# Tail of the expert phase: the last pair's scatter split around the final down product onto other PSUM banks, and the final norm's square sums taken per half tile as the adds land

A Trainium2 kernel in raw Bass, reviewed for correctness before it was run.

## The reference

~~~python
import jax, jax.numpy as jnp
from jax import lax
import numpy as np
D_MODEL = 1024
BATCH = 1
SEQ = 256
DEPTH = 1
DEC_BATCH = 8
DEC_SEQ = 16
PAST_LEN = 512
CHUNK = 64
EPS = 1e-6
DN_HEADS = 4
DN_HEAD_DIM = 128
DN_WIDTH = DN_HEADS * DN_HEAD_DIM
DN_CONV = 4
SC_WIDTH = 256
SC_CONV = 3
MEM_LEN = 256
MEM_HEADS = 4
MEM_HEAD_DIM = 64
MEM_WIDTH = MEM_HEADS * MEM_HEAD_DIM
MIX_WIDTH = DN_WIDTH + SC_WIDTH + MEM_WIDTH
N_BRANCH = 3
IN_WIDTH = 4 * DN_WIDTH + 2 * DN_HEADS + 3 * SC_WIDTH + MEM_WIDTH + N_BRANCH * D_MODEL
N_EXPERTS = 32
TOP_K = 4
D_FF = D_MODEL
SWIGLU_ALPHA = 1.702
SWIGLU_LIMIT = 7.0
kernel_name = 'hybrid_deltanet_shortconv_mem_moe_stream_step'
def rmsnorm(x, w):
    xf = x.astype(jnp.float32)
    y = xf * lax.rsqrt(jnp.mean(xf * xf, axis=-1, keepdims=True) + EPS)
    return (y * w.astype(jnp.float32)).astype(x.dtype)
def l2norm(x):
    xf = x.astype(jnp.float32)
    return xf * lax.rsqrt(jnp.sum(xf * xf, axis=-1, keepdims=True) + EPS)
def causal_conv(x, buf, w):
    width, t = w.shape[0], x.shape[1]
    xp = jnp.concatenate([buf.astype(x.dtype), x], axis=1)
    y = w[0] * xp[:, 0:t]
    for j in range(1, width):
        y = y + w[j] * xp[:, j:j + t]
    return y.astype(x.dtype), xp[:, t:]
def gated_delta_chunked(q, k, v, g, beta, s0):
    b, t, h, dk = q.shape
    dv = v.shape[-1]
    L = CHUNK if t % CHUNK == 0 else t
    n = t // L
    def blocks(a):
        a = a.astype(jnp.float32).reshape((b, n, L, h) + a.shape[3:])
        return jnp.moveaxis(a, (1, 3), (0, 2))
    qc, kc, vc = blocks(q), blocks(k), blocks(v)
    gc, bc = blocks(g), blocks(beta)
    cum = jnp.cumsum(gc, axis=-1)
    causal = jnp.tril(jnp.ones((L, L), dtype=bool))
    strict = jnp.tril(jnp.ones((L, L), dtype=bool), -1)
    diff = cum[..., :, None] - cum[..., None, :]
    decay = jnp.where(causal, jnp.exp(jnp.where(causal, diff, 0.0)), 0.0)
    kk = jnp.einsum('nbhik,nbhjk->nbhij', kc, kc)
    a_mat = jnp.where(strict, decay * kk, 0.0) * bc[..., :, None]
    t_mat = a_mat + jnp.eye(L, dtype=jnp.float32)
    rhs = jnp.concatenate([bc[..., None] * vc, (bc * jnp.exp(cum))[..., None] * kc], axis=-1)
    sol = lax.linalg.triangular_solve(t_mat, rhs, left_side=True, lower=True, unit_diagonal=True)
    w_v, w_k = sol[..., :dv], sol[..., dv:]
    qk = jnp.einsum('nbhik,nbhjk->nbhij', qc, kc) * decay
    q_dec = jnp.exp(cum)[..., None] * qc
    k_dec = jnp.exp(cum[..., -1:] - cum)[..., None] * kc
    c_dec = jnp.exp(cum[..., -1])
    def step(s, xs):
        w_v_c, w_k_c, qk_c, q_c, k_c, d_c = xs
        u = w_v_c - jnp.einsum('bhlk,bhkv->bhlv', w_k_c, s)
        o = jnp.einsum('bhlk,bhkv->bhlv', q_c, s) + jnp.einsum('bhij,bhjv->bhiv', qk_c, u)
        s = d_c[..., None, None] * s + jnp.einsum('bhlk,bhlv->bhkv', k_c, u)
        return s, o
    s_final, o = lax.scan(step, s0.astype(jnp.float32), (w_v, w_k, qk, q_dec, k_dec, c_dec))
    o = jnp.moveaxis(o, (0, 2), (1, 3)).reshape(b, t, h, dv)
    return o, s_final
def split_in(proj):
    sizes = [DN_WIDTH, DN_WIDTH, DN_WIDTH, DN_HEADS, DN_HEADS, DN_WIDTH,
             SC_WIDTH, SC_WIDTH, SC_WIDTH, MEM_WIDTH, D_MODEL, D_MODEL, D_MODEL]
    offs = [int(o) for o in np.cumsum(sizes)[:-1]]
    return jnp.split(proj, offs, axis=-1)
def memory_kv(mem, mem_norm_w, w_mem_kv):
    b, m, _ = mem.shape
    kv = rmsnorm(mem, mem_norm_w) @ w_mem_kv
    mk, mv = jnp.split(kv, 2, axis=-1)
    return (mk.reshape(b, m, MEM_HEADS, MEM_HEAD_DIM), mv.reshape(b, m, MEM_HEADS, MEM_HEAD_DIM))
def mem_attend(q, mk, mv):
    s = jnp.einsum('bthd,bmhd->bhtm', q.astype(jnp.float32), mk.astype(jnp.float32)) * (MEM_HEAD_DIM ** -0.5)
    p = jax.nn.softmax(s, axis=-1)
    return jnp.einsum('bhtm,bmhd->bthd', p, mv.astype(jnp.float32)).astype(q.dtype)
def moe(x, w_router, b_router, w_gate, b_gate, w_up, b_up, w_down, b_down):
    bsz, t, d = x.shape
    n_tok = bsz * t
    xf = x.reshape(n_tok, d)
    logits = xf.astype(jnp.float32) @ w_router.astype(jnp.float32) + b_router.astype(jnp.float32)
    top_val, top_idx = lax.top_k(logits, TOP_K)
    gate = jax.nn.softmax(top_val, axis=-1)
    nk = n_tok * TOP_K
    flat_e = top_idx.reshape(nk)
    flat_tok = jnp.repeat(jnp.arange(n_tok, dtype=jnp.int32), TOP_K)
    order = jnp.argsort(flat_e)
    se, stok, sgate = flat_e[order], flat_tok[order], gate.reshape(nk)[order]
    blk = max(8, min(128, nk // N_EXPERTS))
    n_blocks = -(-nk // blk) + N_EXPERTS
    counts = jnp.bincount(flat_e, length=N_EXPERTS)
    pcounts = (counts + blk - 1) // blk * blk
    starts = jnp.cumsum(counts) - counts
    pends = jnp.cumsum(pcounts)
    pstarts = pends - pcounts
    dest = pstarts[se] + jnp.arange(nk, dtype=jnp.int32) - starts[se]
    rows = jnp.full((n_blocks * blk,), n_tok, dtype=jnp.int32).at[dest].set(stok)
    xpad = jnp.concatenate([xf, jnp.zeros((1, d), xf.dtype)], axis=0)
    xb = xpad[rows].reshape(n_blocks, blk, d)
    block_e = jnp.minimum(jnp.searchsorted(pends, jnp.arange(n_blocks, dtype=jnp.int32) * blk, side='right'), N_EXPERTS - 1)
    def expert_block(args):
        xblk, e = args
        gl = jnp.minimum(xblk @ w_gate[e] + b_gate[e], SWIGLU_LIMIT)
        ul = jnp.clip(xblk @ w_up[e] + b_up[e], -SWIGLU_LIMIT, SWIGLU_LIMIT)
        return ((ul + 1.0) * (gl * jax.nn.sigmoid(SWIGLU_ALPHA * gl))) @ w_down[e] + b_down[e]
    yb = lax.map(expert_block, (xb, block_e)).reshape(n_blocks * blk, d)
    pair = yb[dest] * sgate[:, None].astype(yb.dtype)
    out = jax.ops.segment_sum(pair, stok, num_segments=n_tok)
    return out.reshape(bsz, t, d).astype(x.dtype)
def trunk_layer(x, dn_conv_buf, dn_state, sc_conv_buf, mem_k, mem_v, p):
    b, t, _ = x.shape
    xn = rmsnorm(x, p['norm1_w'])
    proj = xn @ p['w_in']
    (q, k, v, a_logit, b_logit, dn_gate, sc_b, sc_c, sc_h, mq, g_dn, g_sc, g_mem) = split_in(proj)
    qkv, new_dn_conv = causal_conv(jnp.concatenate([q, k, v], axis=-1), dn_conv_buf, p['dn_conv_w'])
    q, k, v = jnp.split(jax.nn.silu(qkv), 3, axis=-1)
    q = l2norm(q.reshape(b, t, DN_HEADS, DN_HEAD_DIM)) * (DN_HEAD_DIM ** -0.5)
    k = l2norm(k.reshape(b, t, DN_HEADS, DN_HEAD_DIM))
    v = v.reshape(b, t, DN_HEADS, DN_HEAD_DIM)
    beta = jax.nn.sigmoid(b_logit.astype(jnp.float32))
    g = -jnp.exp(p['dn_A_log'].astype(jnp.float32)) * jax.nn.softplus(a_logit.astype(jnp.float32) + p['dn_dt_bias'].astype(jnp.float32))
    o, new_dn_state = gated_delta_chunked(q, k, v, g, beta, dn_state)
    o = o * lax.rsqrt(jnp.mean(o * o, axis=-1, keepdims=True) + EPS) * p['dn_norm_w'].astype(jnp.float32)
    o = o * jax.nn.silu(dn_gate.reshape(b, t, DN_HEADS, DN_HEAD_DIM).astype(jnp.float32))
    y_dn = o.reshape(b, t, DN_WIDTH).astype(x.dtype)
    conv_out, new_sc_conv = causal_conv(sc_c * sc_h, sc_conv_buf, p['sc_conv_w'])
    y_sc = sc_b * conv_out
    y_mem = mem_attend(mq.reshape(b, t, MEM_HEADS, MEM_HEAD_DIM), mem_k, mem_v).reshape(b, t, MEM_WIDTH)
    w_br = p['w_br']
    merged = (jax.nn.sigmoid(g_dn) * (y_dn @ w_br[:DN_WIDTH])
              + jax.nn.sigmoid(g_sc) * (y_sc @ w_br[DN_WIDTH:DN_WIDTH + SC_WIDTH])
              + jax.nn.sigmoid(g_mem) * (y_mem @ w_br[DN_WIDTH + SC_WIDTH:]))
    h = x + (merged @ p['w_o']).astype(x.dtype)
    h = h + moe(rmsnorm(h, p['norm2_w']), p['w_router'], p['b_router'], p['w_gate'], p['b_gate'],
                p['w_up'], p['b_up'], p['w_down'], p['b_down'])
    return h, new_dn_conv, new_dn_state.astype(x.dtype), new_sc_conv
def setup_inputs(seed: int = 0) -> dict:
    key = jax.random.key(seed)
    ks = jax.random.split(key, 32)
    f32 = jnp.float32
    def nrm(kk, shape, scale):
        return jax.random.normal(kk, shape, f32) * scale
    def gain(kk, shape):
        return 1.0 + 0.02 * jax.random.normal(kk, shape, f32)
    return {
        'x_prompt': nrm(ks[0], (BATCH, SEQ, D_MODEL), 1.0),
        'x_sample': nrm(ks[1], (DEC_BATCH, DEC_SEQ, D_MODEL), 1.0),
        'mem_prompt': nrm(ks[2], (BATCH, MEM_LEN, D_MODEL), 1.0),
        'state_dn': nrm(ks[3], (DEPTH, DEC_BATCH, DN_HEADS, DN_HEAD_DIM, DN_HEAD_DIM), 0.1),
        'state_dn_conv': nrm(ks[4], (DEPTH, DEC_BATCH, DN_CONV - 1, 3 * DN_WIDTH), 1.0),
        'state_sc_conv': nrm(ks[5], (DEPTH, DEC_BATCH, SC_CONV - 1, SC_WIDTH), 1.0),
        'cache_mem_k': nrm(ks[6], (DEPTH, DEC_BATCH, MEM_LEN, MEM_HEADS, MEM_HEAD_DIM), 1.0),
        'cache_mem_v': nrm(ks[7], (DEPTH, DEC_BATCH, MEM_LEN, MEM_HEADS, MEM_HEAD_DIM), 1.0),
        'w_in': nrm(ks[8], (DEPTH, D_MODEL, IN_WIDTH), D_MODEL ** -0.5),
        'dn_conv_w': nrm(ks[9], (DEPTH, DN_CONV, 3 * DN_WIDTH), DN_CONV ** -0.5),
        'dn_A_log': jnp.log(jax.random.uniform(ks[10], (DEPTH, DN_HEADS), f32, 1.0, 16.0)),
        'dn_dt_bias': jax.random.uniform(ks[11], (DEPTH, DN_HEADS), f32, -6.0, -3.0),
        'dn_norm_w': gain(ks[12], (DEPTH, DN_HEAD_DIM)),
        'sc_conv_w': nrm(ks[13], (DEPTH, SC_CONV, SC_WIDTH), SC_CONV ** -0.5),
        'mem_norm_w': gain(ks[14], (DEPTH, D_MODEL)),
        'w_mem_kv': nrm(ks[15], (DEPTH, D_MODEL, 2 * MEM_WIDTH), D_MODEL ** -0.5),
        'w_br': nrm(ks[16], (DEPTH, MIX_WIDTH, D_MODEL), MIX_WIDTH ** -0.5),
        'w_o': nrm(ks[17], (DEPTH, D_MODEL, D_MODEL), D_MODEL ** -0.5),
        'norm1_w': gain(ks[18], (DEPTH, D_MODEL)),
        'norm2_w': gain(ks[19], (DEPTH, D_MODEL)),
        'w_router': nrm(ks[20], (DEPTH, D_MODEL, N_EXPERTS), D_MODEL ** -0.5),
        'b_router': nrm(ks[21], (DEPTH, N_EXPERTS), 0.01),
        'w_gate': nrm(ks[22], (DEPTH, N_EXPERTS, D_MODEL, D_FF), D_MODEL ** -0.5),
        'b_gate': nrm(ks[23], (DEPTH, N_EXPERTS, D_FF), 0.01),
        'w_up': nrm(ks[24], (DEPTH, N_EXPERTS, D_MODEL, D_FF), D_MODEL ** -0.5),
        'b_up': nrm(ks[25], (DEPTH, N_EXPERTS, D_FF), 0.01),
        'w_down': nrm(ks[26], (DEPTH, N_EXPERTS, D_FF, D_MODEL), D_FF ** -0.5),
        'b_down': nrm(ks[27], (DEPTH, N_EXPERTS, D_MODEL), 0.01),
        'final_norm_w': gain(ks[28], (D_MODEL,)),
    }
def reference(x_prompt, x_sample, mem_prompt, state_dn, state_dn_conv, state_sc_conv, cache_mem_k, cache_mem_v,
              w_in, dn_conv_w, dn_A_log, dn_dt_bias, dn_norm_w, sc_conv_w, mem_norm_w, w_mem_kv, w_br, w_o,
              norm1_w, norm2_w, w_router, b_router, w_gate, b_gate, w_up, b_up, w_down, b_down, final_norm_w):
    hp, hs = x_prompt, x_sample
    bp = x_prompt.shape[0]
    p_dn, p_dnc, p_scc, p_mk, p_mv = [], [], [], [], []
    s_dn, s_dnc, s_scc = [], [], []
    for l in range(DEPTH):
        p = {'w_in': w_in[l], 'dn_conv_w': dn_conv_w[l], 'dn_A_log': dn_A_log[l], 'dn_dt_bias': dn_dt_bias[l],
             'dn_norm_w': dn_norm_w[l], 'sc_conv_w': sc_conv_w[l], 'w_br': w_br[l], 'w_o': w_o[l],
             'norm1_w': norm1_w[l], 'norm2_w': norm2_w[l], 'w_router': w_router[l], 'b_router': b_router[l],
             'w_gate': w_gate[l], 'b_gate': b_gate[l], 'w_up': w_up[l], 'b_up': b_up[l],
             'w_down': w_down[l], 'b_down': b_down[l]}
        mk, mv = memory_kv(mem_prompt, mem_norm_w[l], w_mem_kv[l])
        hp, dnc, dns, scc = trunk_layer(
            hp, jnp.zeros((bp, DN_CONV - 1, 3 * DN_WIDTH), hp.dtype),
            jnp.zeros((bp, DN_HEADS, DN_HEAD_DIM, DN_HEAD_DIM), jnp.float32),
            jnp.zeros((bp, SC_CONV - 1, SC_WIDTH), hp.dtype), mk, mv, p)
        p_dn.append(dns); p_dnc.append(dnc); p_scc.append(scc); p_mk.append(mk); p_mv.append(mv)
        hs, dnc2, dns2, scc2 = trunk_layer(hs, state_dn_conv[l], state_dn[l], state_sc_conv[l],
                                           cache_mem_k[l], cache_mem_v[l], p)
        s_dn.append(dns2); s_dnc.append(dnc2); s_scc.append(scc2)
    y_prompt = rmsnorm(hp, final_norm_w)
    y_sample = rmsnorm(hs, final_norm_w)
    return (y_prompt, y_sample, jnp.stack(p_dn), jnp.stack(p_dnc), jnp.stack(p_scc), jnp.stack(p_mk), jnp.stack(p_mv),
            jnp.stack(s_dn), jnp.stack(s_dnc), jnp.stack(s_scc))
_drawn_inputs = setup_inputs
def setup_inputs(seed=0):
    import zlib
    import numpy as np
    out = dict(_drawn_inputs(seed))
    spreads = {}
    factors = {'mem_norm_w': 2.884, 'b_gate': 8.0, 'b_up': 8.0, 'b_down': 8.0, 'final_norm_w': 2.736}
    for name, (base, spread) in spreads.items():
        noise = np.random.default_rng([zlib.crc32(name.encode()), seed]).standard_normal(out[name].shape)
        drawn = base * np.exp(spread * noise) if base else spread * noise
        out[name] = __import__('jax').numpy.asarray(drawn.astype(out[name].dtype))
    for name, factor in factors.items():
        out[name] = (out[name] * factor).astype(out[name].dtype)
    return out
~~~

## The kernel before

This version passed the check below.

Parts that the change does not touch are left out, as marked.

~~~python
from contextlib import ExitStack
import concourse.bass as bass
import numpy as np
from concourse import mybir
P = 128
F32 = mybir.dt.float32
I32 = mybir.dt.int32
ALU = mybir.AluOpType
ACT = mybir.ActivationFunctionType
AX = mybir.AxisListType
EPS = 1e-6
HEADS = 4
CAP = 64
LIMIT = 7.0
ALPHA = 1.702
LEVELS = (1, 2, 4, 8, 16, 32)
CONST_COLS = {}
_at = 0
for _name, _n in (
    ("ident", P), ("ones", P), ("upto_prompt", P), ("upto_sample", P), ("block_prompt", P), ("block_sample", P),
    ("before", P), *((f"level{s}", 64) for s in LEVELS), ("upto64_prompt", 64), ("upto64_sample", 64), ("ident64", 64),
    ("seq4", 4), ("slots2", 2 * CAP), ("rounds", 24),
# ... lines 23 to 25 left out
CONST_WIDTH = _at
# ... lines 27 to 49 left out
def build(nc, A):
    D = A["x_prompt"].shape[2]
    KT8 = D // P
    E = A["w_router"].shape[2]
    TILES = 3
    TOK = TILES * P
    NSEQ = A["x_sample"].shape[0]
    LS = A["x_sample"].shape[1]
    MAX_OVER = TOK * 4 // CAP
    NQKV = 12
    LP = 3 + 256
    WP = LP + NSEQ * (3 + LS)
    SP2 = 2 + 256
    WS = SP2 + NSEQ * (2 + LS)
    TRUNK_PIECES = 17
    TRUNK_SLOT = (0, 1, 2, 3, 0, 1, 2, 0, 1, 2, 1, 2, 1, 2, 0, 4, 5)
    BR_SIDE, BR_DELTA, GATE_PIECES, OUT_PIECES = 7, 14, (8, 9, 10, 11, 12, 13), (15, 16)
    ctx = ExitStack()
    with ctx:
        def sb(name, shape, dt=F32):
            return ctx.enter_context(nc.sbuf_tensor("sb_" + name, shape, dt))
        def sem(name):
            return ctx.enter_context(nc.semaphore("s_" + name))
# ... lines 73 to 77 left out
        def lay(name, shape, dt=F32, over=None, skip=0):
            words = int(np.prod(shape[1:]))
            words = (words + 7) // 8 * 8
            if over is None:
                at[name] = cursor[0]
                cursor[0] += words
                assert cursor[0] <= slab_words, (name, cursor[0])
            else:
                at[name] = at[over] + skip
            return nc.alloc_sbuf_tensor_at("sb_" + name, shape, dt, offset=slab_at + 4 * at[name])
# ... lines 88 to 107 left out
        small = lay("small", [P, 256])
        over = lay("over", [1, 1 + MAX_OVER], I32)
        pos = lay("pos", [P, 3, E], over="scor")
        gate = lay("gate", [P, 3, E], over="mq", skip=256)
        shift = lay("shift", [P, MAX_OVER], over="mq", skip=384 + 256)
        biases = lay("biases", [P, 2, E, KT8], over="cw")
        assert at["cw"] + 512 <= at["scor"]
# ... lines 115 to 119 left out
        hg = lay("hg", [P, 512], over="rq", skip=2048)
        sg = lay("sg", [P, 512], over="rq", skip=2560)
        hidT = lay("hidT", [P, 4, 2, CAP], over="rq", skip=3072)
        y_sb = lay("y_sb", [P, 2, 512], over="rq", skip=3584)
        assert at["rq"] + 4608 <= at["dg"]
        pgT = lay("pgT", [P, 2, TOK], over="r1")
        onehot = lay("onehot", [P, 3, 2, CAP], over="r1", skip=768)
        pg = lay("pg", [P, 2, 3, 2 * CAP], over="r1", skip=1152)
# ... lines 128 to 131 left out
        ps = ctx.enter_context(nc.psum_tensor("ps", [P, 8 * 512], F32))
# ... lines 133 to 162 left out
        PJ_WAB, PJ_MEM, PJ_MQ, PJ_SC, PJ_GATE, PJ = 12, 13, 15, 17, 23, 27
        def pj_bank(q):
            return q % 4 if q < PJ_SC else 1 + q % 3
        PJ_BEFORE = [max([p + 1 for p in range(q) if pj_bank(p) == pj_bank(q)], default=0) for q in range(PJ)]
        kc = rd[:, 0:4096].rearrange("p (s m n) -> p s m n", s=NSEQ, m=2)
# ... lines 168 to 191 left out
        LEVEL_TILES = [(n, t) for n in range(1, len(LEVELS)) for t in range(TILES) if n < (4 if t == 2 else 6)]
        LEVEL_AT = {nt: k for k, nt in enumerate(LEVEL_TILES)}
        def levels_of(n):
            return [t for t in range(TILES) if (n, t) in LEVEL_AT]
        GROUPS = 24
        SIDE = 16
# ... lines 198 to 201 left out
        def group_start(k):
            return 10 * k if k <= SIDE else 10 * SIDE + 12 * (k - SIDE)
        def fill_bank(m):
            return 1 + m % 3
        FILLS = [("pre", 0, 4), ("pre", 1, 6), ("pre", 2, 4), ("pre", 3, 6), ("pre", 4, 4), ("pre", 5, 6), ("F", 0, 2)]
# ... lines 207 to 212 left out
        UNITS = {}
        for _name, _n, _units in FILLS:
            UNITS[_name, _n] = _units + (list(UNITS.values())[-1] if UNITS else 0)
        ALL_UNITS = group_start(GROUPS)
        assert UNITS["sp", 3] <= 10 * SIDE
        x2 = xn[:, :].rearrange("p (a t n) -> p a t n", a=3, t=KT8)
        x2T = r1[:, 0:3072].rearrange("p (t n) -> p t n", t=KT8)
        w2b = r1[:, 3072:4096]
        wr = mq[:, 0, 0:256].rearrange("p (t e) -> p t e", t=KT8)
        tables = r1[:, 4096:4800]
        br = tables[:, 0:E]
        lg = tables[:, 32:128].rearrange("p (a e) -> p a e", a=3)
        rt = [tables[:, 128 + 96 * k:224 + 96 * k].rearrange("p (a e) -> p a e", a=3) for k in range(6)]
        gT = gates_t[0:E, :]
        bd = down_bias[0:E, :]
        SLOTS = (3, 1, 2, 0, 4, 5, 6, 7)
        def slot(q):
            s = SLOTS[q % 8]
            return ring[:, s, :] if s < 6 else ring2[:, s - 6, :]
        def order(kind, n):
            return {"gate": 6 * n - (2 if n else 0), "up": 6 * n + 2, "down": 6 * n + (6 if n < E - 1 else 4)}[kind]
        MATS = ("gate", "up", "down")
        PIECES = 6 * E
        def acc_banks(r, a):
            if r == E // 2:
                return ((6, 7), (2, 5), (0, 1))[a]
            return ((6, 7), (2, 5), (6, 7))[a]
        names = """init cst n1_in mem_in rows_in vec_in wab_in kc_in vc_in st_in rout_in bdn_in fw_in
            ss mean rt5 xs xtr xT cwtr cwT pj pjev conv silu co cotr cor kv_out corout bias_in
            sq nsum nadd nsqrt norm
            ktr kT qm sc soft pexp pn ptr pT pv ym
            gates gcum cum gex gbr cumb ddif dexp kk kke tok toke dready fin fcp yready yc gready lv zero qds wkt nwk u uev
            oready otok otr oev osum onorm osqrt snew st_upd um yd st_all
            ab abx abl abg
            gp gz gsig mrg wo hadd ss2 rt2 x2 x2tr x2T lgm lgx sel posm gtr gT overx
            P xg xe gev gtn gbd hg sgm gm ugv utn ubd ucl hf pgtr pgtev yev acc accrd used
            fss frt fo fout out""".split()
        assert len(set(names)) == len(names)
        S = {n: sem(n) for n in names}
        x_in = [sem(f"x_in{k}") for k in range(TILES)]
        loaded = [sem(f"loaded{k}") for k in range(6)]
        piece_in = [sem(f"piece_in{k}") for k in range(8)]
        vlink, olink = sem("vlink"), sem("olink")
        block = ctx.enter_context(nc.Block())
        win = A["w_in"][0].rearrange("(p t) n -> p t n", t=KT8)
        wbr = A["w_br"][0].rearrange("(k p) n -> p k n", p=P)
        wo = A["w_o"][0].rearrange("(k p) n -> p k n", p=P)
        gcol = 3080
        trunk = [win[:, :, c:c + 512] for c in (0, 512, 1024)]
        trunk += [A["w_mem_kv"][0].rearrange("(p t) n -> p t n", t=KT8)]
        trunk += [win[:, :, c:c + 512] for c in (2568, 2056, 1544)]
        trunk += [wbr[:, 4:8, :]]
        trunk += [win[:, :, gcol + 1024 * b + 512 * half:gcol + 1024 * b + 512 * half + 512] for half in range(2) for b in (1, 2)]
        trunk += [win[:, :, gcol + 512 * half:gcol + 512 * half + 512] for half in range(2)]
        trunk += [wbr[:, 0:4, :]]
# ... lines 268 to 277 left out
        def _(sp_):
            dma = sp_.dma_start
            def through(n):
# ... lines 281 to 286 left out
                elif n == BR_DELTA:
                    sp_.wait_ge(S["gz"], GROUPS)
                else:
                    sp_.wait_ge(S["wo"], 3 * (n - 14))
            def trunk_piece(n):
                slot = TRUNK_SLOT[n]
                before = [m for m in range(n) if TRUNK_SLOT[m] == slot]
                if before:
                    through(before[-1])
                wide = ring[:, slot, :].rearrange("p (k n) -> p k n", k=4) if n in (BR_SIDE, BR_DELTA) else piece(slot)
                dma(wide, trunk[n]).then_inc(loaded[slot], 16)
            for t in range(2):
# ... lines 299 to 375 left out
            matrix("up", 1)
            sp_.wait_ge(S["accrd"], 6)
            dma(fw[:, :], A["final_norm_w"].partition_broadcast(P)).then_inc(S["fw_in"], 16)
            for n in range(1, E - 1):
# ... lines 380 to 382 left out
            matrix("down", E - 1)
            sp_.wait_ge(S["overx"], 1)
            n_over = sp_.value_load(over[0:1, 0:1], min_val=0, max_val=MAX_OVER)
            with sp_.If(n_over > 0):
                with sp_.Fori(0, MAX_OVER) as i:
                    with sp_.If(n_over > i):
                        expert = sp_.value_load(over[0:1, bass.ds(i + 1, 1)], min_val=0, max_val=E - 1)
                        sp_.wait_ge(S["used"], 6 * i + PIECES)
                        for c, kind in enumerate(MATS):
                            half(kind, expert, 0, 2 * c)
                            half(kind, expert, 1, 2 * c + 1)
            for t in range(TILES):
                sp_.wait_ge(S["fo"], t + 1)
                dma(yp[t] if t < 2 else ys, outb[:, t, :]).then_inc(S["fout"], 16)
            sp_.wait_ge(S["fout"], 48)
            sp_.wait_ge(S["out"], 64)
            sp_.wait_ge(S["kv_out"], 32)
# ... lines 400 to 404 left out
        HALVES = (slice(0, 64), slice(64, 128))
# ... lines 406 to 410 left out
        def _(pe):
# ... lines 412 to 414 left out
            def tokens_turned(t):
                pe.wait_ge(S["xs"], t + 1)
                src = xs[:, t, :] if t < 3 else xs_mem[:, t - 3, :]
                b = 2 * t if t < 3 else 4 + 2 * (t - 3)
                for k in range(KT8):
                    last = tr(bank(b + k // 4)[:, (k % 4) * P:(k % 4 + 1) * P], src[:, k::KT8])
# ... lines 421 to 482 left out
            def keys_turned(i):
# ... lines 484 to 486 left out
                for b in range(2):
                    for m in range(2):
                        src = kc[:, s, m, b * P:(b + 1) * P] if s < 8 else kvp[:, m, b * P:(b + 1) * P]
                        last = tr(bank((0, 6, 7)[i % 3])[:, (2 * b + m) * P:(2 * b + m + 1) * P], src)
                last.then_inc(S["ktr"], 1)
# ... lines 492 to 623 left out
            def key_products(t):
                if t:
                    pe.wait_ge(S["kke"], t)
                for hh in range(HEADS):
                    for q in range(2):
                        for j, rows in enumerate(HALVES):
                            own = slice(t * P + 64 * j, t * P + 64 * j + 64)
                            last = mm(bank(7)[rows, 256 * q + hh * 64:256 * q + hh * 64 + 64], qkv[:, 4 + hh, own],
                                      qkv[:, hh if q else 4 + hh, own], start=True, stop=True)
                last.then_inc(S["kk"], 1)
            def token_major(t):
# ... lines 635 to 670 left out
            for n in range(1, len(LEVELS)):
                for t in levels_of(n):
                    k = LEVEL_AT[n, t]
                    if n == 1:
                        pe.wait_ge(S["fcp"], t + 1)
                    else:
                        pe.wait_ge(S["lv"], LEVEL_AT[n - 1, t] + 1)
                    if k >= 2:
# ... lines 679 to 857 left out
                for c in range(4):
                    last = tr(bank(3)[:, c * P:(c + 1) * P], g_sb[:, c::4])
                last.then_inc(S["gtn"], 1)
            def up_turned(n):
                pe.wait_ge(S["ugv"], n + 1)
                for c in range(4):
                    last = tr(bank(4)[:, c * P:(c + 1) * P], u_sb[:, c::4])
                last.then_inc(S["utn"], 1)
            def slots_turned(i):
                for a in range(TILES):
                    last = tr(bank(6 + i)[:, a * P:(a + 1) * P], pg[:, i, a, :])
                last.then_inc(S["pgtr"], 1)
            def scatter(r, a, banks, items=2):
                for i in range(items):
                    for j in range(2):
                        last = mm(bank(banks[j]), pgT[64 * j:64 * j + 64, i, a * P:(a + 1) * P],
                                  y_sb[64 * j:64 * j + 64, i, :], start=(i == 0), stop=(i == items - 1))
                last.then_inc(S["acc"], 1)
            def down_biases(a, banks):
                for j in range(2):
                    last = mm(bank(banks[j]), gT[:, a * P:(a + 1) * P], bd[:, 512 * j:512 * j + 512], start=True, stop=True)
                last.then_inc(S["acc"], 1)
            def item(n, last=False):
                m, i = divmod(n, 2)
                gate_turned(n)
                product("up", order("up", n), 1, gathered(i), landed)
                if i == 0:
                    if n == 0:
                        pe.wait_ge(S["bdn_in"], 16)
                    else:
                        pe.wait_ge(S["yev"], n)
                        pe.wait_ge(S["pgtev"], n)
                    for a in range(TILES):
                        if a == 2:
                            pe.wait_ge(S["accrd"], 6 * m + 2)
                        if n == 0:
                            down_biases(a, acc_banks(m, a))
                        else:
                            scatter(m, a, acc_banks(m, a))
                elif not last:
                    pe.wait_ge(S["pgtev"], n + 1)
                    gather(m + 1)
                up_turned(n)
                if not last:
                    if i == 1:
                        pe.wait_ge(S["xe"], 2 * m + 4)
                    product("gate", order("gate", n + 1), 0, gathered(1 - i), landed)
                if i == 0:
                    pe.wait_ge(S["accrd"], 6 * m + 6)
                    slots_turned(0)
                    slots_turned(1)
                pe.wait_ge(S["hf"], n + 1)
                if n:
                    pe.wait_ge(S["yev"], n)
                product("down", order("down", n), 2, hidden, landed)
            gather(0)
            pe.wait_ge(S["xe"], 2)
            product("gate", 0, 0, gathered(0), landed)
            pe.wait_ge(S["gT"], 1)
            for n in range(E):
                item(n, last=n == E - 1)
            pe.wait_ge(S["yev"], E)
            pe.wait_ge(S["pgtev"], E)
            for a in range(TILES):
                scatter(E // 2, a, acc_banks(E // 2, a))
            pe.wait_ge(S["overx"], 1)
            n_over = pe.value_load(over[0:1, 0:1], min_val=0, max_val=MAX_OVER)
            with pe.If(n_over > 0):
                with pe.Fori(0, MAX_OVER) as i:
                    with pe.If(n_over > i):
                        n = i + E
                        r = i + E // 2 + 1
                        def again(q):
                            return 16 * i + 16 * (PIECES // 8) + 16
                        pe.wait_ge(S["accrd"], 6 * r)
                        gather(i + E // 2, items=1)
                        pe.wait_ge(S["xe"], 2 * i + E + 2)
                        product("gate", 0, 0, gathered(0), again)
                        gate_turned(n)
                        product("up", 2, 1, gathered(0), again)
                        up_turned(n)
                        slots_turned(0)
                        pe.wait_ge(S["hf"], n + 1)
                        product("down", 4, 2, hidden, again)
                        pe.wait_ge(S["yev"], n + 1)
                        pe.wait_ge(S["pgtev"], n + 1)
                        for a in range(TILES):
                            if a:
                                pe.wait_ge(S["accrd"], 6 * r + 2 * a)
                            scatter(r, a, (6, 7), items=1)
        @block.scalar
        def _(act):
            f = nc.scalar.activation
            act.wait_ge(S["init"], 1)
            f(small[:, 61:62], small[:, 60:61], ACT.Sqrt)
            def x_square(t):
                act.wait_ge(x_in[t], 16)
                f(xs[:, t, :], h[:, t, :], ACT.Square, accum_out=small[:, 40 + t:41 + t]).then_inc(S["ss"], 1)
            def x_root(t):
                act.wait_ge(S["mean"], t + 1)
                f(small[:, 46 + t:47 + t], small[:, 40 + t:41 + t], ACT.Sqrt).then_inc(S["rt5"], 1)
            x_square(0)
            x_square(1)
# ... lines 961 to 971 left out
            def evacuate(q):
# ... lines 973 to 987 left out
                elif q < PJ_GATE:
                    last = f(cT[:, q - 21, :], b[:, 0:TOK], ACT.Copy)
                else:
                    act.wait_ge(S["norm"], 2)
                    last = f(dg[:, q - PJ_GATE, :], b[:, 0:TOK], ACT.Silu)
                last.then_inc(S["pjev"], 1)
            def squares(g):
                act.wait_ge(S["silu"], 4 * g + 4)
                f(sq4, qkv[:, 4 * g:4 * g + 4, :], ACT.Square).then_inc(S["sq"], 1)
            def norm_root(g):
                act.wait_ge(S["nadd"], g + 1)
                f(nr4[:, :, :], nr4[:, :, :], ACT.Sqrt).then_inc(S["nsqrt"], 1)
            evacuate(0)
            evacuate(1)
# ... lines 1002 to 1004 left out
            for t in range(2):
                f(xs_mem[:, t, :], mem[:, t, :], ACT.Square, accum_out=small[:, 43 + t:44 + t]).then_inc(S["ss"], 1)
            act.wait_ge(S["mean"], 4)
            f(small[:, 49:51], small[:, 43:45], ACT.Sqrt).then_inc(S["rt5"], 1)
            for c in range(2, NQKV):
                evacuate(c)
# ... lines 1011 to 1040 left out
            def exps(t):
# ... lines 1042 to 1044 left out
                for hh in range(4):
                    last = f(prob[:, hh, :], bank(4 + hh // 2)[:, (hh % 2) * 256:(hh % 2) * 256 + 256], ACT.Exp,
                             bias=small[:, 160 + hh:161 + hh], scale=0.125, accum_out=small[:, 164 + hh:165 + hh])
                last.then_inc(S["pexp"], 1)
            def probs(t):
# ... lines 1050 to 1126 left out
            def output_parts(t, b):
                f(oS, bank(b).rearrange("p (h n) -> p h n", h=4), ACT.Copy)
                f(osq, bank(b).rearrange("p (h n) -> p h n", h=4), ACT.Square).then_inc(S["oev"], 1)
            def output_root(t):
                act.wait_ge(S["onorm"], t + 1)
                f(osq, osq, ACT.Sqrt).then_inc(S["osqrt"], 1)
            for g in range(4):
                t, b = divmod(g, 2)
# ... lines 1135 to 1159 left out
            for t in range(TILES):
                act.wait_ge(S["hadd"], 4 + t)
                last = f(x2[:, t, :, :].rearrange("p t n -> p (t n)"), h[:, t, :], ACT.Square, accum_out=small[:, 40 + t:41 + t])
            last.then_inc(S["ss2"], 1)
            act.wait_ge(S["rt2"], 1)
            f(small[:, 46:49], small[:, 40:43], ACT.Sqrt).then_inc(S["rt2"], 1)
            act.wait_ge(S["lgx"], 1)
            f(rt[2], rt[1], ACT.Exp).then_inc(S["lgx"], 1)
# ... lines 1168 to 1176 left out
                f(g_sb[:, :], bank(0), ACT.Copy).then_inc(S["gev"], 1)
            def u_out(n, q0):
                act.wait_ge(S["used"], q0 + 2)
                f(u_sb[:, :], bank(1), ACT.Copy).then_inc(S["ugv"], 1)
            def y_out(n, q0, i):
                act.wait_ge(S["used"], q0 + 2)
                f(y_sb[:, i, :], bank(2), ACT.Copy).then_inc(S["yev"], 1)
            def slots_out(count, i):
                act.wait_ge(S["pgtr"], count)
                f(pgT[:, i, :], bank(6 + i)[:, 0:TOK], ACT.Copy).then_inc(S["pgtev"], 1)
            def sigmoid(n):
                act.wait_ge(S["hg"], n + 1)
                f(sg[:, :], hg[:, :], ACT.Sigmoid, scale=ALPHA).then_inc(S["sgm"], 1)
            x_out(0)
            g_out(0, 0)
            for n in range(E):
                sigmoid(n)
                u_out(n, order("up", n))
                if n < E - 1:
                    if n % 2:
                        x_out(n // 2 + 1)
                    g_out(n + 1, order("gate", n + 1))
                if n % 2 == 0:
                    slots_out(n + 1, 0)
                    slots_out(n + 2, 1)
                y_out(n, order("down", n), n % 2)
            act.wait_ge(S["overx"], 1)
            n_over = act.value_load(over[0:1, 0:1], min_val=0, max_val=MAX_OVER)
            with act.If(n_over > 0):
                with act.Fori(0, MAX_OVER) as i:
                    with act.If(n_over > i):
                        n = i + E
                        x_out(i + E // 2, items=1)
                        g_out(n, 6 * i + PIECES)
                        sigmoid(n)
                        u_out(n, 6 * i + PIECES + 2)
                        slots_out(n + 1, 0)
                        y_out(n, 6 * i + PIECES + 4, 0)
            act.wait_ge(S["fss"], 1)
            for t in range(TILES):
                last = f(bank(2 * t, 2), h[:, t, :], ACT.Square, accum_out=small[:, 40 + t:41 + t])
            last.then_inc(S["fss"], 1)
            act.wait_ge(S["frt"], 1)
            f(small[:, 46:49], small[:, 40:43], ACT.Sqrt).then_inc(S["frt"], 1)
        @block.vector
        def _(dve):
            v = nc.vector
            own = [0]
            def link(ins):
                own[0] += 1
                ins.then_inc(vlink, 1)
                dve.wait_ge(vlink, own[0])
            v.memset(small[:, 60:61], 1.0).then_inc(S["init"], 1)
            v.memset(xp[:, :, 0:3], 0.0)
            link(v.memset(sp[:, :, 0:2], 0.0))
            def mean(a, n):
                ins = v.tensor_scalar(small[:, 40 + a:40 + a + n], small[:, 40 + a:40 + a + n], 1.0 / D, EPS, ALU.mult, ALU.add)
                ins.then_inc(S["mean"], 1)
            def x_mean(t):
                dve.wait_ge(S["ss"], t + 1)
                mean(t, 1)
            def x_inverse(t):
                dve.wait_ge(S["rt5"], t + 1)
                link(v.reciprocal(small[:, 52 + t:53 + t], small[:, 46 + t:47 + t]))
            def x_scaled(t):
                src, dst = (h[:, t, :], xs[:, t, :]) if t < 3 else (mem[:, t - 3, :], xs_mem[:, t - 3, :])
                v.tensor_scalar(dst, src, small[:, 52 + t:53 + t], None, ALU.mult).then_inc(S["xs"], 1)
            def x_weighted(t):
                dve.wait_ge(S["xtr"], t + 1)
                b = 2 * t if t < 3 else 4 + 2 * (t - 3)
                for k in range(2):
                    dst = xnT[:, 4 * k:4 * k + 4, t * P:(t + 1) * P] if t < 3 else mT[:, 4 * k:4 * k + 4, (t - 3) * P:(t - 2) * P]
                    c = 4 * k + (0 if t < 3 else 16)
                    last = v.tensor_tensor(dst, bank(b + k).rearrange("p (t n) -> p t n", t=4),
                                           norms[:, c:c + 4].unsqueeze(2).to_broadcast([P, 4, P]), ALU.mult)
# ... lines 1252 to 1269 left out
            def conv(c):
                n = WP - 3
                acc = conv_acc[c % 2][:, 0:n]
                dve.wait_ge(S["pjev"], c + 1)
                if c >= 2:
                    dve.wait_ge(S["silu"], c - 1)
                link(v.tensor_scalar(acc, xp[:, c, 0:n], cwv[:, c, 24:25], None, ALU.mult))
                for j in range(1, 4):
                    ins = v.scalar_tensor_tensor(out=acc, in0=xp[:, c, j:j + n], scalar=cwv[:, c, 24 + j:25 + j],
                                                 in1=acc, op0=ALU.mult, op1=ALU.add)
                    if j < 3:
                        link(ins)
                ins.then_inc(S["conv"], 1)
            def norm_add(g):
# ... lines 1284 to 1286 left out
                for k in range(2):
                    sums = bank(4 + 2 * k, 2).rearrange("p (c n) -> p c n", c=2)
                    last = v.tensor_scalar(nr4[:, 2 * k:2 * k + 2, :], sums[:, :, 0:TOK], EPS, None, ALU.add)
                last.then_inc(S["nadd"], 1)
            def norm_scale(g):
                dve.wait_ge(S["nsqrt"], g + 1)
                link(v.reciprocal(nr4[:, :, :], nr4[:, :, :]))
                v.scalar_tensor_tensor(out=qkv[:, 4 * g:4 * g + 4, :], in0=qkv[:, 4 * g:4 * g + 4, :],
                                       scalar=(float(P) ** -0.5 if g == 0 else 1.0), in1=nr4[:, :, :], op0=ALU.mult,
                                       op1=ALU.mult).then_inc(S["norm"], 1)
            conv(0)
# ... lines 1298 to 1385 left out
            def merges(units):
                while merged[0] < GROUPS and group_start(merged[0] + 1) <= units:
# ... lines 1388 to 1393 left out
                    if b == 1:
                        ins = v.tensor_tensor(dst, own, z, ALU.mult)
                    else:
                        link(v.tensor_tensor(own, own, z, ALU.mult))
                        dve.wait_ge(S["mrg"], k)
# ... lines 1399 to 1462 left out
            def output_norm(t, b):
                dve.wait_ge(S["osum"], t + 1)
                v.tensor_scalar(osq, bv4(b), 1.0 / P, EPS, ALU.mult, ALU.add).then_inc(S["onorm"], 1)
                dve.wait_ge(S["osqrt"], t + 1)
                link(v.reciprocal(osq, osq))
# ... lines 1468 to 1470 left out
            for g in range(4):
                t, b = divmod(g, 2)
                dve.wait_ge(S["snew"], g + 1)
                if g == 0:
                    v.tensor_copy(st[:, :, :], bv4(7)).then_inc(S["st_upd"], 1)
                else:
                    for hh in range(HEADS):
                        last = v.scalar_tensor_tensor(out=st[:, hh, :], in0=st[:, hh, :],
# ... lines 1479 to 1518 left out
            dve.wait_ge(S["ss2"], 1)
            v.tensor_scalar(small[:, 40:43], small[:, 40:43], 1.0 / D, EPS, ALU.mult, ALU.add).then_inc(S["rt2"], 1)
            dve.wait_ge(S["rt2"], 2)
            dve.wait_ge(S["rout_in"], 48)
# ... lines 1523 to 1576 left out
            def gate_in(n, bias):
                dve.wait_ge(S["gtn"], n + 1)
                v.tensor_tensor(kc4(hg[:, :]), kc4(bank(3)), bias, ALU.add).then_inc(S["gbd"], 1)
                dve.wait_ge(S["gbd"], n + 1)
                v.tensor_scalar(hg[:, :], hg[:, :], LIMIT, None, ALU.min).then_inc(S["hg"], 1)
            def gate_mul(n):
                dve.wait_ge(S["sgm"], n + 1)
                v.tensor_tensor(hg[:, :], hg[:, :], sg[:, :], ALU.mult).then_inc(S["gm"], 1)
            def up_in(n, bias):
                dve.wait_ge(S["utn"], n + 1)
# ... lines 1587 to 1591 left out
                v.scalar_tensor_tensor(out=hidT[:, :, :, :], in0=hidT[:, :, :, :], scalar=1.0, in1=kc4(hg[:, :]),
                                       op0=ALU.add, op1=ALU.mult).then_inc(S["hf"], 1)
            def add(count, a, banks):
                dve.wait_ge(S["acc"], count)
                for j in range(2):
                    o = h[:, a, 512 * j:512 * j + 512]
                    v.tensor_tensor(o, o, bank(banks[j]), ALU.add).then_inc(S["accrd"], 1)
            def item(n):
                m, i = divmod(n, 2)
                gate_in(n, biased(0, n))
# ... lines 1602 to 1605 left out
                if i == 0:
                    for a in range(TILES):
                        if m:
                            dve.wait_ge(S["accrd"], 6 * m)
                        add(3 * m + a + 1, a, acc_banks(m, a))
                up_in(n, biased(1, n))
            place(pos[:, :, 0:2], gate[:, :, 0:2])
            nb = t2[:, 1, :]
            end = t2[:, 2, :]
            link(v.tensor_scalar(nb, cnt, float(CAP), None, ALU.is_gt))
            for r in range(2, 6):
                link(v.tensor_scalar(t3[:, 0, :], cnt, float(CAP * r), None, ALU.is_gt))
                link(v.tensor_tensor(nb, nb, t3[:, 0, :], ALU.add))
            link(v.tensor_tensor_scan(end, nb, t5[:, 0, :], 0.0, ALU.add, ALU.add))
            big = r1[:, 2048:2048 + MAX_OVER * E].rearrange("p (i e) -> p i e", i=MAX_OVER)
            lst = r1[:, 2816:2816 + 2 * MAX_OVER].rearrange("p (k i) -> p k i", k=2)
            link(v.tensor_tensor(big, const("rounds").unsqueeze(2).to_broadcast([P, MAX_OVER, E]),
                                 end.unsqueeze(1).to_broadcast([P, MAX_OVER, E]), ALU.is_ge))
            link(v.tensor_reduce(lst[:, 0, :], big, AX.X, ALU.add))
            link(v.tensor_tensor(big, big, nb.unsqueeze(1).to_broadcast([P, MAX_OVER, E]), ALU.mult))
            link(v.tensor_reduce(lst[:, 1, :], big, AX.X, ALU.add))
            link(v.tensor_tensor(lst[:, 1, :], const("rounds"), lst[:, 1, :], ALU.subtract))
            v.tensor_scalar(shift[:, :], lst[:, 1, :], 1.0, float(CAP), ALU.add, ALU.mult)
            v.tensor_scalar(over[0:1, 1:1 + MAX_OVER], lst[0:1, 0, :], float(E - 1), None, ALU.min)
            v.tensor_copy(over[0:1, 0:1], end[0:1, E - 1:E]).then_inc(S["overx"], 1)
            dve.wait_ge(S["bias_in"], 32)
            for n in range(E):
                item(n)
            dve.wait_ge(S["accrd"], 3 * E)
            for a in range(TILES):
                add(3 * (E // 2) + a + 1, a, acc_banks(E // 2, a))
            n_over = dve.value_load(over[0:1, 0:1], min_val=0, max_val=MAX_OVER)
            with dve.If(n_over > 0):
                with dve.Fori(0, MAX_OVER) as i:
                    with dve.If(n_over > i):
                        n = i + E
                        expert = dve.value_load(over[0:1, bass.ds(i + 1, 1)], min_val=0, max_val=E - 1)
                        own_slot = small[:, 216:219]
                        v.tensor_scalar(own_slot, pos[:, :, bass.ds(expert, 1)].rearrange("p a o -> p (a o)"),
                                        shift[:, bass.ds(i, 1)], None, ALU.subtract).then_inc(olink, 1)
                        own_gate = small[:, 220:223]
                        v.tensor_copy(own_gate, gate[:, :, bass.ds(expert, 1)].rearrange("p a o -> p (a o)")).then_inc(olink, 1)
                        dve.wait_ge(olink, 4 * i + 2)
                        dve.wait_ge(S["pgtr"], n)
                        v.tensor_tensor(onehot[:, :, 0, :], const("slots2")[:, 0:CAP].unsqueeze(1).to_broadcast([P, 3, CAP]),
                                        own_slot.unsqueeze(2).to_broadcast([P, 3, CAP]), ALU.is_equal).then_inc(olink, 1)
                        dve.wait_ge(olink, 4 * i + 3)
                        v.tensor_tensor(pg[:, 0, :, :].rearrange("p a (u c) -> p a u c", u=2),
                                        onehot[:, :, 0, :].unsqueeze(2).to_broadcast([P, 3, 2, CAP]),
                                        own_gate.unsqueeze(2).unsqueeze(3).to_broadcast([P, 3, 2, CAP]),
                                        ALU.mult).then_inc(S["P"], 1)
                        v.memset(small[:, 224:225], 0.0).then_inc(olink, 1)
                        own_bias = [biases[:, k, bass.ds(expert, 1), :].rearrange("p e x -> p (e x)")
                                    .rearrange("p (j c) -> p c j", j=2).unsqueeze(3)
                                    .to_broadcast([P, 4, 2, CAP]) for k in range(2)]
                        gate_in(n, own_bias[0])
                        gate_mul(n)
                        up_in(n, own_bias[1])
                        for a in range(TILES):
                            dve.wait_ge(S["accrd"], 6 * i + 3 * E + 6 + 2 * a)
                            add(3 * i + 3 * (E // 2) + 4 + a, a, (6, 7))
            v.memset(small[:, 210:211], 0.0).then_inc(S["fss"], 1)
            dve.wait_ge(S["fss"], 2)
            v.tensor_scalar(small[:, 40:43], small[:, 40:43], 1.0 / D, EPS, ALU.mult, ALU.add).then_inc(S["frt"], 1)
            dve.wait_ge(S["frt"], 2)
            dve.wait_ge(S["fw_in"], 16)
            link(v.reciprocal(small[:, 52:55], small[:, 46:49]))
            for t in range(TILES):
                v.scalar_tensor_tensor(out=outb[:, t, :], in0=h[:, t, :], scalar=small[:, 52 + t:53 + t], in1=fw[:, :],
                                       op0=ALU.mult, op1=ALU.mult).then_inc(S["fo"], 1)
_INS = ['x_prompt', 'x_sample', 'mem_prompt', 'state_dn', 'state_dn_conv', 'state_sc_conv', 'cache_mem_k', 'cache_mem_v',
        'w_in', 'dn_conv_w', 'dn_A_log', 'dn_dt_bias', 'dn_norm_w', 'sc_conv_w', 'mem_norm_w', 'w_mem_kv', 'w_br', 'w_o',
        'norm1_w', 'norm2_w', 'w_router', 'b_router', 'w_gate', 'b_gate', 'w_up', 'b_up', 'w_down', 'b_down',
        'final_norm_w']
_OUTS = [(1, 256, 1024), (8, 16, 1024), (1, 1, 4, 128, 128), (1, 1, 3, 1536), (1, 1, 2, 256), (1, 1, 256, 4, 64),
         (1, 1, 256, 4, 64), (1, 8, 4, 128, 128), (1, 8, 3, 1536), (1, 8, 2, 256)]
def kernel(**inputs):
    import concourse.bacc as _bacc
    from concourse.bass_utils import run_bass_kernel_spmd as _run
    nc = _bacc.Bacc("TRN2", target_bir_lowering=False, num_devices=1)
    arrays, aps = {}, {}
    for name in _INS:
        a = np.ascontiguousarray(inputs[name])
        arrays[f"in_{name}_dram"] = a
        aps[name] = nc.dram_tensor(f"in_{name}_dram", a.shape, mybir.dt.from_np(a.dtype), kind="ExternalInput").ap()
    arrays["in_consts_dram"] = constant_table()
    aps["consts"] = nc.dram_tensor("in_consts_dram", (P, CONST_WIDTH), F32, kind="ExternalInput").ap()
    for i, shape in enumerate(_OUTS):
        aps[f"out_{i}"] = nc.dram_tensor(f"out_{i}_dram", shape, F32, kind="ExternalOutput").ap()
# ... lines 1695 to 1698 left out
~~~

## The change

The change shortens the end of the kernel. The last pair's scatter is split by expert: the first expert's share is multiplied into six free PSUM banks while the hidden layer of expert 31 is still being formed, and only the second share waits for the last down product. ScalarE then squares each 512-column half of `h` as soon as VectorE has added it, with the sqrt table and the overflow count fetched early. If overflow rounds run, the sums are recomputed afterwards under two new semaphores.

~~~diff
--- before.py
+++ after.py
@@ -234,9 +234,9 @@
         MATS = ("gate", "up", "down")
         PIECES = 6 * E
         def acc_banks(r, a):
             if r == E // 2:
-                return ((6, 7), (2, 5), (0, 1))[a]
+                return ((6, 7), (5, 0), (1, 3))[a]
             return ((6, 7), (2, 5), (6, 7))[a]
         names = """init cst n1_in mem_in rows_in vec_in wab_in kc_in vc_in st_in rout_in bdn_in fw_in
             ss mean rt5 xs xtr xT cwtr cwT pj pjev conv silu co cotr cor kv_out corout bias_in
             sq nsum nadd nsqrt norm
@@ -245,9 +245,9 @@
             oready otok otr oev osum onorm osqrt snew st_upd um yd st_all
             ab abx abl abg
             gp gz gsig mrg wo hadd ss2 rt2 x2 x2tr x2T lgm lgx sel posm gtr gT overx
             P xg xe gev gtn gbd hg sgm gm ugv utn ubd ucl hf pgtr pgtev yev acc accrd used
-            fss frt fo fout out""".split()
+            fss fadd fsr frt fo fout out""".split()
         assert len(set(names)) == len(names)
         S = {n: sem(n) for n in names}
         x_in = [sem(f"x_in{k}") for k in range(TILES)]
         loaded = [sem(f"loaded{k}") for k in range(6)]
@@ -872,8 +872,15 @@
                     for j in range(2):
                         last = mm(bank(banks[j]), pgT[64 * j:64 * j + 64, i, a * P:(a + 1) * P],
                                   y_sb[64 * j:64 * j + 64, i, :], start=(i == 0), stop=(i == items - 1))
                 last.then_inc(S["acc"], 1)
+            def last_scatter(a, i):
+                banks = acc_banks(E // 2, a)
+                for j in range(2):
+                    last = mm(bank(banks[j]), pgT[64 * j:64 * j + 64, i, a * P:(a + 1) * P], y_sb[64 * j:64 * j + 64, i, :],
+                              start=(i == 0), stop=(i == 1))
+                if i == 1:
+                    last.then_inc(S["acc"], 1)
             def down_biases(a, banks):
                 for j in range(2):
                     last = mm(bank(banks[j]), gT[:, a * P:(a + 1) * P], bd[:, 512 * j:512 * j + 512], start=True, stop=True)
                 last.then_inc(S["acc"], 1)
@@ -897,9 +904,15 @@
                 elif not last:
                     pe.wait_ge(S["pgtev"], n + 1)
                     gather(m + 1)
                 up_turned(n)
-                if not last:
+                if last:
+                    pe.wait_ge(S["yev"], n)
+                    pe.wait_ge(S["pgtev"], n + 1)
+                    pe.wait_ge(S["gbd"], n + 1)
+                    for a in range(TILES):
+                        last_scatter(a, 0)
+                else:
                     if i == 1:
                         pe.wait_ge(S["xe"], 2 * m + 4)
                     product("gate", order("gate", n + 1), 0, gathered(1 - i), landed)
                 if i == 0:
@@ -916,11 +929,10 @@
             pe.wait_ge(S["gT"], 1)
             for n in range(E):
                 item(n, last=n == E - 1)
             pe.wait_ge(S["yev"], E)
-            pe.wait_ge(S["pgtev"], E)
             for a in range(TILES):
-                scatter(E // 2, a, acc_banks(E // 2, a))
+                last_scatter(a, 1)
             pe.wait_ge(S["overx"], 1)
             n_over = pe.value_load(over[0:1, 0:1], min_val=0, max_val=MAX_OVER)
             with pe.If(n_over > 0):
                 with pe.Fori(0, MAX_OVER) as i:
@@ -1191,18 +1203,27 @@
             g_out(0, 0)
             for n in range(E):
                 sigmoid(n)
                 u_out(n, order("up", n))
+                if n == E - 1:
+                    f(small[:, 61:62], small[:, 60:61], ACT.Sqrt)
+                    act.wait_ge(S["overx"], 1)
+                    n_over = act.value_load(over[0:1, 0:1], min_val=0, max_val=MAX_OVER)
                 if n < E - 1:
                     if n % 2:
                         x_out(n // 2 + 1)
                     g_out(n + 1, order("gate", n + 1))
                 if n % 2 == 0:
                     slots_out(n + 1, 0)
                     slots_out(n + 2, 1)
                 y_out(n, order("down", n), n % 2)
-            act.wait_ge(S["overx"], 1)
-            n_over = act.value_load(over[0:1, 0:1], min_val=0, max_val=MAX_OVER)
+            def last_square(a, j):
+                f(sg[:, :], h[:, a, 512 * j:512 * j + 512], ACT.Square, accum_out=small[:, 40 + 2 * a + j:41 + 2 * a + j])\
+                    .then_inc(S["fss"], 1)
+            for a in range(TILES):
+                for j in range(2):
+                    act.wait_ge(S["accrd"], 3 * E + 2 * a + j + 1)
+                    last_square(a, j)
             with act.If(n_over > 0):
                 with act.Fori(0, MAX_OVER) as i:
                     with act.If(n_over > i):
                         n = i + E
@@ -1211,14 +1232,14 @@
                         sigmoid(n)
                         u_out(n, 6 * i + PIECES + 2)
                         slots_out(n + 1, 0)
                         y_out(n, 6 * i + PIECES + 4, 0)
-            act.wait_ge(S["fss"], 1)
-            for t in range(TILES):
-                last = f(bank(2 * t, 2), h[:, t, :], ACT.Square, accum_out=small[:, 40 + t:41 + t])
-            last.then_inc(S["fss"], 1)
+                act.wait_ge(S["fadd"], 1)
+                for a in range(TILES):
+                    last = f(bank(2 * a, 2), h[:, a, :], ACT.Square, accum_out=small[:, 40 + 2 * a:41 + 2 * a])
+                last.then_inc(S["fsr"], 1)
             act.wait_ge(S["frt"], 1)
-            f(small[:, 46:49], small[:, 40:43], ACT.Sqrt).then_inc(S["frt"], 1)
+            f(small[:, 46:49], small[:, 56:59], ACT.Sqrt).then_inc(S["frt"], 1)
         @block.vector
         def _(dve):
             v = nc.vector
             own = [0]
@@ -1628,15 +1649,18 @@
             v.tensor_scalar(shift[:, :], lst[:, 1, :], 1.0, float(CAP), ALU.add, ALU.mult)
             v.tensor_scalar(over[0:1, 1:1 + MAX_OVER], lst[0:1, 0, :], float(E - 1), None, ALU.min)
             v.tensor_copy(over[0:1, 0:1], end[0:1, E - 1:E]).then_inc(S["overx"], 1)
             dve.wait_ge(S["bias_in"], 32)
-            for n in range(E):
+            for n in range(E - 1):
                 item(n)
+            dve.wait_ge(S["overx"], 1)
+            n_over = dve.value_load(over[0:1, 0:1], min_val=0, max_val=MAX_OVER)
+            item(E - 1)
             dve.wait_ge(S["accrd"], 3 * E)
             for a in range(TILES):
                 add(3 * (E // 2) + a + 1, a, acc_banks(E // 2, a))
-            n_over = dve.value_load(over[0:1, 0:1], min_val=0, max_val=MAX_OVER)
             with dve.If(n_over > 0):
+                dve.wait_ge(S["fss"], 6)
                 with dve.Fori(0, MAX_OVER) as i:
                     with dve.If(n_over > i):
                         n = i + E
                         expert = dve.value_load(over[0:1, bass.ds(i + 1, 1)], min_val=0, max_val=E - 1)
@@ -1663,11 +1687,13 @@
                         up_in(n, own_bias[1])
                         for a in range(TILES):
                             dve.wait_ge(S["accrd"], 6 * i + 3 * E + 6 + 2 * a)
                             add(3 * i + 3 * (E // 2) + 4 + a, a, (6, 7))
-            v.memset(small[:, 210:211], 0.0).then_inc(S["fss"], 1)
-            dve.wait_ge(S["fss"], 2)
-            v.tensor_scalar(small[:, 40:43], small[:, 40:43], 1.0 / D, EPS, ALU.mult, ALU.add).then_inc(S["frt"], 1)
+                v.memset(small[:, 41:46:2], 0.0).then_inc(S["fadd"], 1)
+                dve.wait_ge(S["fsr"], 1)
+            dve.wait_ge(S["fss"], 6)
+            link(v.tensor_tensor(small[:, 56:59], small[:, 40:45:2], small[:, 41:46:2], ALU.add))
+            v.tensor_scalar(small[:, 56:59], small[:, 56:59], 1.0 / D, EPS, ALU.mult, ALU.add).then_inc(S["frt"], 1)
             dve.wait_ge(S["frt"], 2)
             dve.wait_ge(S["fw_in"], 16)
             link(v.reciprocal(small[:, 52:55], small[:, 46:49]))
             for t in range(TILES):
~~~

## The check

The check is the build for the chip, then a run in the instruction-level simulator with its race detector on. The run must end, and the outputs must be finite and agree with the reference within bounds. The ways it can end:

A. it passes
B. a data race: two accesses to the same memory (SBUF, PSUM or DRAM) that nothing orders, a PSUM bank conflict among them
C. a semaphore race: a wait that different increments can meet, or an increment or clear that is not ordered with a wait and can change what the wait sees
D. deadlock or hang: instructions wait on each other for ever, whether the build finds the cycle, the simulator stops, or the run times out
E. NaN or inf turns up in an output or on the way
F. wrong values: finite, but they differ from the reference by more than the check allows
G. a read of memory that was never written or still holds another tile's data, or an access out of bounds
H. the build refuses the kernel: no space, an operand or instruction that the hardware rules do not allow, or a check of the builder such as low-precision accumulation
I. the chip stops the program with an error

## The review, before the run

Counts use E = 32, TILES = 3, PIECES = 192.

**Banks of the split scatter.** `last_scatter(a, 0)` opens groups in (6,7), (5,0), (1,3) inside item 31.
- Banks 6 and 7 last held the slot transposes of item 30. `slots_out` brings `pgtev` to 32, and PE waits for `n + 1` = 32.
- Bank 5 was last read by the adds of round 15. Item 30 already waited `accrd >= 6 * m + 6` = 96, and the last item issues no gather.
- Bank 0 was evacuated into `g_sb`, which `gate_turned(31)` transposes. Its wait is in an omitted part, but the old code relied on it too.
- Bank 1 was evacuated into `u_sb`, which `up_turned` covers with `ugv >= 32`.
- Bank 3 is read by `gate_in(31)`. The new `pe.wait_ge(S["gbd"], n + 1)` orders that read first.
- Bank 4, still read by `up_in(31)`, and bank 2, the down product, are outside the set.

**Open accumulation groups.** Six groups stay open across the down product. The PSUM page of the Trainium skill says a starting matmul clears written-bits over its whole bank, so sharing a bank would lose the first share. Here each group has its own bank and the down product uses bank 2. Item 31 has i = 1, so no `slots_turned` touches banks 6 and 7. The second share adds correctly.

**Operands.** `y_sb[:, 0]` needs `yev >= 31`, which is waited. `y_out(31)` writes `y_sb[:, 1]`, which is disjoint. The second share waits `yev >= 32`.

**Counts.** `acc` is 48 after round 15. Only i = 1 increments it, giving 49 to 51, and DVE waits `3 * (E // 2) + a + 1` = 49 to 51. `accrd` goes from 96 to 102. ACT waits 97 + 2a + j, which matches the a, j order of `add`. `fss` gets six increments, all from ACT, and DVE waits 6. The old DVE increment of `fss` is gone.

**Deadlock.** PE in item 31 needs `gbd` 32, which needs only `gtn` 32, already issued. `ugv` 32 follows `sigmoid(31)`, which needs `hg` 32 from the same `gate_in`. DVE and ACT wait for `overx`, incremented before the expert loop. No cycle appears.

**Overflow branch.** DVE waits `fss >= 6` before it changes `h` again, so the early squares finish reading. PE waits `accrd >= 102` before reusing any bank. After the loop the memset clears columns 41, 43 and 45, and `fadd` lets ACT rewrite 40, 42 and 44 from complete rows. `fsr` returns to DVE. ACT's writes to banks 0 to 5 follow every DVE read of them. Untaken, neither new semaphore is waited on.

**Final norm.** Columns 40, 42, 44 plus 41, 43, 45 go to 56:59. `link` separates the sum from the in-place scale, and ACT takes the root from 56:59. Column 56 may have served the memory norm far earlier, long finished. `accum_out` already overwrote columns 40 to 42 in earlier phases. No stale sum survives.

**Scratch `sg`.** `gate_mul(31)` reads `sg`, feeding `hg` and `hf`. The down product, `yev`, `acc` and `accrd` follow, so the first `last_square` comes after that read.

**Least trusted place.** Six `last_square` calls write the same `sg[:, :]` with no ACT-to-ACT wait between them; the `accrd` waits come from DVE. The old tail used separate banks `bank(2 * t, 2)`. Nothing reads these squares, and the ScalarE queue is strict FIFO by the PSUM page of the Trainium skill. The kernel's pattern of one increment on the last of several instructions already relies on in-order completion. A strict detector could still object to write after write on one engine. That is the main residual risk.

**Resources.** About 152 semaphores are named, and no SBUF is added. Strided slices such as `g_sb[:, c::4]` already build.

Chances: A 68%, B 18%, C 2%, D 3%, E 1%, F 4%, G 1%, H 2%, I 1%.

Forecast: A

## The result

The version failed with a data race.

~~~text
RaceCondition: Single-core race (core 0)
WRITE(sb_sg_80) without proper synchronization with prior op WRITE(sb_sg_80) which is Activation instruction #381, but this WRITE is only synchronized with Activation instructions through #380.
Prior Instruction I-6176 : ACT Activation wait:S[s_accrd]>=97 out=[dt.float32@sb_sg_80_set:[[512, 128], [1, 512]], dt.float32@sb_small_69_set+40:[[256, 128], [1, 1]]] in=[dt.float32@sb_h_50_set:[[3072, 128], [1, 512]], 0, 1, 0] func=ActivationFunctionType.Square  update:S[s_fss]++1
Current Instruction I-6178 : ACT Activation wait:S[s_accrd]>=98 out=[dt.float32@sb_sg_80_set:[[512, 128], [1, 512]], dt.float32@sb_small_69_set+41:[[256, 128], [1, 1]]] in=[dt.float32@sb_h_50_set+512:[[3072, 128], [1, 512]], 0, 1, 0] func=ActivationFunctionType.Square  update:S[s_fss]++1
~~~

## The repair

A later version passed the same check. Against the failing version:

~~~diff
--- before.py
+++ after.py
@@ -1211,19 +1211,19 @@
                 if n < E - 1:
                     if n % 2:
                         x_out(n // 2 + 1)
                     g_out(n + 1, order("gate", n + 1))
                 if n % 2 == 0:
                     slots_out(n + 1, 0)
                     slots_out(n + 2, 1)
                 y_out(n, order("down", n), n % 2)
             def last_square(a, j):
-                f(sg[:, :], h[:, a, 512 * j:512 * j + 512], ACT.Square, accum_out=small[:, 40 + 2 * a + j:41 + 2 * a + j])\
+                f(outb[:, a, 512 * j:512 * j + 512], h[:, a, 512 * j:512 * j + 512], ACT.Square, accum_out=small[:, 40 + 2 * a + j:41 + 2 * a + j])\
                     .then_inc(S["fss"], 1)
             for a in range(TILES):
                 for j in range(2):
                     act.wait_ge(S["accrd"], 3 * E + 2 * a + j + 1)
                     last_square(a, j)
             with act.If(n_over > 0):
                 with act.Fori(0, MAX_OVER) as i:
                     with act.If(n_over > i):
                         n = i + E
~~~

## Why

The fault is the scratch destination in `last_square`: `f(sg[:, :], h[:, a, 512 * j:512 * j + 512], ACT.Square, ...)`. All six calls write the whole of `sg`, and no call waits for the one before it.

The message names the first two calls. I-6176 waits `s_accrd` >= 97 and puts its sum in column 40 of `small`, so it is a = 0, j = 0. I-6178 waits >= 98 and uses column 41, so it is a = 0, j = 1. The two sums go to different columns and the two inputs are different halves of `h`. Only the `sg` output overlaps, and that is the range the tool reports.

**What the second wait carries.** `accrd` is incremented by VectorE in `add`, once per half. For round 16, `add` waits only `S["acc"]`, which PE raises on the last matmul of `last_scatter(a, 1)`. PE issues those after `pe.wait_ge(S["yev"], E)`, and ScalarE raises `yev` in `y_out`.

So a wait on `accrd` at 97 or 98 reaches back to ScalarE's `y_out` of item 31. That is the last activation in code before the squares, which agrees with "only synchronized with Activation instructions through #380", the first square being #381.

The step from 97 to 98 is VectorE finishing its second half. Between those adds VectorE waits for nothing from ScalarE. Each square does increment `fss`, but ScalarE never waits on `fss`, and VectorE waits for it only after the six adds of round 16. The second write of `sg` therefore has no ordering against the first. The same holds for each later neighbouring pair among the six; the tool stopped at the first.

Two orderings around this are sound. The first square may overwrite `sg`, because the chain through `yev`, `acc` and `accrd` reaches back past `sigmoid(31)` and past the use of `sg` in `gate_mul`. The old tail had no such overlap either: it wrote `bank(2 * t, 2)`, a different pair of banks for each of its three squares.

**The repair.** Its one changed line sends each square to `outb[:, a, 512 * j:512 * j + 512]`. The six destinations are disjoint, so there is no pair among the six left to order. The `accrd` waits, the `fss` increments and the sums in `small` stay as they were.

VectorE later writes the same parts of `outb` in the final scaling. It does so after `dve.wait_ge(S["fss"], 6)`, and all six increments come from these squares, so that reuse is ordered. This cures the overlap rather than hiding it, and costs no extra wait on ScalarE. The bank remapping, the split scatter, `fadd`, `fsr` and the early load of `n_over` are untouched, and the repaired version passed with them.

Keeping `sg` and making ScalarE wait on `fss` for the previous square before each next one would also order the writes. That is not run.

The evidence does not show where `outb` lies in the slab, since its layout line is left out; the passing run shows that the reuse was ordered on the path it took. Whether the overflow rounds were entered in any of these runs is not shown either.

## On a chip

Probably only the checker objects. By the code, nothing reads the squares left in `sg`: the sums go to separate columns of `small`, and an overflow round would write `sg` anew in `sigmoid` before reading it, after `dve.wait_ge(S["fss"], 6)` has let VectorE go on. Whichever write landed last, the outputs would be the same; this rests on the code and was not run on a chip.

## The review in hindsight

The review found the place and the cause, called it the least trusted, and still chose A, giving B 18%. It wrote that the six calls write `sg[:, :]` "with no ACT-to-ACT wait between them; the `accrd` waits come from DVE", which is what the tool reported.

The step that went wrong was excusing it: "Nothing reads these squares, and the ScalarE queue is strict FIFO". The race detector asks whether two accesses are ordered, not whether the value matters. FIFO issue was taken as an ordering of the writes. The VectorE: DVE Perf Modes page of the Trainium skill reports stale same-engine reads without a semaphore, so queue order should not have closed the point.

The second excuse was that the pattern of "one increment on the last of several instructions already relies on in-order completion". In the printed ScalarE examples, such as `x2[:, t, :, :]`, `prob[:, hh, :]` and `bank(2 * t, 2)`, the grouped instructions write different bytes, so they give no precedent for overlapping writes.

The code held the opposite precedent. `link` makes VectorE wait on its own increment between dependent steps, as in the in-place updates of `acc` in `conv`.

## What to carry to other kernels

When one wide operation is split into several on ScalarE or VectorE, check the throwaway output as well as the useful one: a shared scratch written twice by that engine with nothing ordering the two writes is a race to this detector, even if nobody reads it. A wait on another engine's semaphore orders two such writes only if that engine waited, directly or through other engines, for the first write before its increment, so follow the chain back to the exact instruction. Giving each piece its own region removed the overlap here without an extra wait; such a region still has to be ordered against its earlier and next users.
